# A change to a kernel

A Trainium2 kernel in raw Bass. Each change is traced through the code before it is run; then its result is given, and at the end why.

## The inputs

From the reference program:

~~~python
D_MODEL = 1024
BATCH = 1
SEQ = 512
DEPTH = 2
GRID_W = 64
D_MIX = D_MODEL
ATTN_WIDTH = D_MIX // 2
SSD_WIDTH = D_MIX - ATTN_WIDTH
HEAD_DIM = 64
N_Q_HEADS = ATTN_WIDTH // HEAD_DIM
N_KV_HEADS = 2
KV_WIDTH = N_KV_HEADS * HEAD_DIM
Q_BLOCK = 128
ROPE_THETA = 10000.0
ROPE_AXIS_DIM = HEAD_DIM // 2
SSD_HEAD_DIM = 64
SSD_HEADS = SSD_WIDTH // SSD_HEAD_DIM
SSD_GROUPS = 2
D_STATE = 128
D_CONV = 5
CONV_PAD = D_CONV // 2
CHUNK = 128
CONV_CH = SSD_WIDTH + 2 * SSD_GROUPS * D_STATE
DT_MIN = 0.001
DT_MAX = 0.1
D_IN_PROJ = ATTN_WIDTH + 2 * KV_WIDTH + SSD_WIDTH + CONV_CH + 2 * SSD_HEADS
D_FF = -(-8 * D_MODEL // (3 * 256)) * 256
EPS = 1e-6
DEPTH_2 = 1
HG_HEADS = 8
HG_HEAD_DIM = 128
HG_WIDTH = HG_HEADS * HG_HEAD_DIM
HG_CHUNK = 64
LRU_WIDTH = D_MODEL
LRU_HEADS = 8
LRU_HEAD_DIM = LRU_WIDTH // LRU_HEADS
LRU_CONV = 4
LRU_C = 8.0
CONV_WIDTH = D_MODEL
CONV_KERNEL = 31
N_BRANCH = 3
D_FF_2 = 2816
_first_inputs = second_inputs
_narrow_inputs = second_inputs
def setup_inputs(seed=0):
    out = dict(first_inputs(seed))
    for name, value in second_inputs(seed + 1).items():
        if name != "x":
            out[name + "_2"] = value
    return out
def setup_inputs(seed=0):
    import zlib
    import numpy as np
    out = dict(_drawn_inputs(seed))
    spreads = {}
    factors = {'q_norm_w': 8.0,
     'k_norm_w': 8.0,
     'cv_dw_b_2': 3.15,
     'cv_ln_g_2': 5.155,
     'cv_ln_b_2': 5.108}
    for name, (base, spread) in spreads.items():
        noise = np.random.default_rng([zlib.crc32(name.encode()), seed]).standard_normal(out[name].shape)
        drawn = base * np.exp(spread * noise) if base else spread * noise
        out[name] = __import__('jax').numpy.asarray(drawn.astype(out[name].dtype))
    for name, factor in factors.items():
        out[name] = (out[name] * factor).astype(out[name].dtype)
    return out
~~~

## The kernel

This version passes the check below. Parts that the changes do not touch are left out, as marked.

~~~python
import numpy as np
import concourse.bass as bass
from concourse import mybir
F32 = mybir.dt.float32
F32R = mybir.dt.float32r
U8 = mybir.dt.uint8
ALU = mybir.AluOpType
ACT = mybir.ActivationFunctionType
AX = mybir.AxisListType.X
P = 128
T = 512
D = 1024
# ... lines 13 to 16 left out
RAW = 4
SPL = 4
LOOK = 3
SLOT = 1024
# ... lines 21 to 27 stand in the diff
LAST = len(LEVELS) + 2
TAPS = 31
MIX_PART = {"hf": 1024, "hq": 0, "hg": 3072, "ca": 6144, "cb": 7168}
MIX_ORDER = [(what, j + i) for j in range(0, 6, 2) for group in (("hf",), ("hq",), ("hg",), ("ca", "cb")) for i in range(2) for what in group]
MIX_ORDER += [(what, j) for group in (("hf", "hq", "hg"), ("ca", "cb")) for j in (6, 7) for what in group]
# ... lines 33 to 39 left out
ADD_FFN = (1, 3, 4, 6)
# ... lines 41 to 43 left out
TOKEN_NORM = (0, 2, 6)
GROUP = {
# ... lines 46 to 53 stand in the diff
    **dict.fromkeys(["shi", "sq", "hsq", "rsq", "rosq", "csq", "sv"], "square"),
    **dict.fromkeys(["root", "hroot", "rroot", "roroot", "croot"], "rooted"),
    **dict.fromkeys(["hlo", "flo", "ylo", "yls", "sslo", "tlo", "tlob"], "xlow"),
    **dict.fromkeys(["hhi", "fhi", "yhi", "yhs", "sshi", "thi", "thib"], "xhigh"),
# ... lines 58 to 73 left out
        for part, down in zip(PARTS, DOWN):
# ... lines 75 to 80 left out
        for part, down in zip(PARTS, DOWN):
# ... lines 82 to 112 left out
def columns():
# ... lines 114 to 119 left out
    for name, k in (("fnorm", 8), ("nf1", 8), ("nmix2", 8), ("bin", 88), ("lb", 8), ("hgn", 1), ("lcw", 32),
                    ("lcb", 8), ("lgb", 16), ("lam", 8), ("cvw", 8 * TAPS), ("cvb", 8), ("cvg", 8), ("cvn", 8),
                    ("nf2", 8), ("nfin", 8), ("eps", 1), ("eps5", 1), ("one", 1),
                    ("row0", 1), ("row1", 1)):
        at[name] = n
        n += k
# ... lines 126 to 132 stand in the diff
    "dve_macc dve_cacc dve_max dve_merge dve_mul dve_nrm dve_own dve_pick dve_runb pe_run dve_rf dve_rf0 "
    "dve_rcs dve_root5 dve_rope dve_ry dve_scale dve_stadd dve_tap dve_ulo dve_w dve_w45 dve_xbt dve_xc dve_xd dve_xlow dve_xscale "
    "dve_xtd pool_ya dve_yl dve_yv dve_yz dve_zout pe_cums pe_dec pe_gates pe_lp pe_off pe_ones pe_pv pe_qk pe_prod "
    "pe_ro pe_sc pe_half pe_slot pe_st pe_token pe_turn pe_yb pe_yt act_ytc pool_sac pe_far pe_near dve_up dve_tots dve_warm dve_rolo act_dt act_qhigh dve_qlow "
).split()
TIMES = {
# ... lines 139 to 168 left out
    "up": (("dve", 0.46316),), "pick": (("dve", 0.38827),), "spread": (("act", 0.61122),), "half": (("act", 1.2432),),
    "ry": (("dve", 1.2117),), "ylo": (("dve", 0.6499),), "tap": (("dve", 0.75),), "xbt": (("dve", 1.6509),),
    "ldecay": (("act", 0.59921),), "lclip": (("dve", 1.8772),), "llog": (("act", 0.33339),), "ldiff": (("dve", 1.5808),),
# ... lines 172 to 178 stand in the diff
DELAY = {"v": 0.38043, "zsilu": 0.77358, "pace1": 0.37491, "pace2": 6.0781, "turned": 0.81963, "sums": 0.30369, "ss": 1.401,
         "hsum": 0.075925, "picked": 0.55886, "lru": 5.6906, "sq": 0.27228, "third": 0.17664, "merged": 0.20081, "until": 0.087442}
# ... lines 181 to 183 left out
FUNCTIONS = {
    **dict.fromkeys("root hroot hsq rroot dta ex dexp gsq exp small rln dd eb roroot ldecay llog lmult croot".split(), LOG_EXP),
    **dict.fromkeys("silu zsilu xsilu cvsilu qsilu gsilu".split(), "silu"),
    **dict.fromkeys("fk qsig gsig cbsig gact bsig".split(), "sigmoid"),
# ... lines 188 to 197 stand in the diff
class Order:
    def __init__(self):
        self.slots = plan()
# ... lines 201 to 204 left out
        self.bank, self.after = {}, {}
# ... lines 206 to 208 left out
        self.used = 0
        self.slot_of, self.final, self.low, self.rhs, self.token = {}, {}, {}, {}, {}
        self.first, self.pair_of, self.product_end, self.products = {}, {}, {}, 0
        self.halved = set()
# ... lines 213 to 216 left out
    def add(self, *step):
        group = GROUP.get(step[0], step[0])
        self.count[group] = self.n[step] = self.count.get(group, 0) + 1
        self.steps.append(step)
        t = self.now
        if FUNCTIONS.get(step[0], self.functions) != self.functions:
            self.functions = FUNCTIONS[step[0]]
            self.engine_end["act"] += 1.28
        for engine, us in TIMES.get(step[0], ()):
            t = self.engine_end[engine] = max(t, self.engine_end[engine]) + us
            if engine == "pe":
                self.now = t
            t += HANDOVER
        self.end[step] = t
        return step
# ... lines 232 to 235 left out
        self.bank[key], self.after[key] = b, self.emptied[b]
    def free(self, key, *evictions):
        b = self.bank[key]
        self.held.discard(b)
        self.emptied[b] = list(evictions)
        self.bank_end[b] = max(self.end[step] for _, step in evictions)
# ... lines 242 to 245 left out
    def advance(self, look=LOOK):
        while self.next_split < min(self.next_slot + look, self.used + SPL, len(self.slots)):
            k = self.next_split
            if k - RAW in self.pair_of and not self.summed(self.pair_of[k - RAW]):
                break
# ... lines 251 to 257 stand in the diff
        self.load()
    def slot(self, name, i, r0, c0):
# ... lines 260 to 269 left out
    def spawn(self, chain):
        self.chains.append([self.now, chain])
# ... lines 272 to 303 left out
    def until(self, *steps):
        while any(self.end.get(s, self.now + 1) > self.now for s in steps):
            yield 0.1
    def added(self, *steps):
        while any(s not in self.n for s in steps):
            yield 0.1
# ... lines 310 to 445 left out
        for pair in SEVEN[f]:
# ... lines 447 to 456 left out
        for part, rows in zip(PARTS, DOWN):
# ... lines 458 to 493 left out
    def seven(self, f, gate, up, i, up0, j):
# ... lines 495 to 497 left out
        slots = self.slot(gate, i, 0, j * P), self.slot(up, i, 0, up0 + j * P)
# ... lines 499 to 524 left out
    def combined(self, f):
        yield self.add("sv", f)
        for k in range(4):
            if k < 3:
                done = self.add("ss", f, k)
            else:
                done = self.add("sd", f)
            yield done
            yield self.add("sshi", f, k)
            self.add("sslo", f, k)
# ... lines 535 to 553 stand in the diff
        p = ("out", ADD_FFN[f], j)
        self.rhs[p] = ("F", f)
# ... lines 556 to 565 left out
        for r in PARTS[-1]:
            _, i, nr = self.slot_of[p, r]
# ... lines 568 to 674 left out
    def to_tokens(self, l):
# ... lines 676 to 679 left out
        for i in range(2):
            self.take(("xT", l, i), "side")
            last = self.add("xT", l, i)
# ... lines 683 to 853 left out
    def recurrences(self, *pair):
# ... lines 855 to 859 left out
        for k in range(len(LEVELS) + 1):
            if k > 0:
                for i in pair:
                    up = self.add("up", i, k)
# ... lines 864 to 867 left out
            for i in pair:
                last = self.add("lp", i, k)
# ... lines 870 to 947 left out
    def lru_in(self, j):
# ... lines 949 to 953 left out
        self.spawn(self.lru(j))
        self.product(("lg", j), ("H", 6), "w_in_mix_2", 0, 5120 + j * P)
        self.spawn(self.lru_gate(j))
    def lru_gate(self, j):
# ... lines 958 to 964 stand in the diff
    def lru(self, j):
        if j < 2:
            yield from self.until(("ylo", 7))
# ... lines 968 to 976 left out
        for i in range(2):
            self.take(("gates", j, i), "side")
        yield self.add("gates", j)
        if j > 0:
            yield from self.added(("yl", j - 1))
        gact = self.add("gact", j)
        for i in range(2):
            self.free(("gates", j, i), ("act_gact", gact))
        self.add("ldecay", j)
        yield gact
        yield self.add("lclip", j)
        yield self.add("llog", j)
        yield self.add("ldiff", j)
# ... lines 990 to 1053 left out
    def block2(self):
# ... lines 1055 to 1081 left out
            self.free(("hq", j), ("act_qsilu", self.add("qsilu", j)))
        def last_gate(j):
# ... lines 1084 to 1090 stand in the diff
        taken = {"hf": first_gate, "hq": queries, "hg": last_gate, "ca": conv_value, "cb": self.conv_gate}
        for what, j in MIX_ORDER:
            self.product((what, j), ("H", 6), m, 0, MIX_PART[what] + j * P)
            self.spawn(taken[what](j))
# ... lines 1095 to 1145 left out
        for _ in range(2):
# ... lines 1147 to 1153 left out
def build(nc, xkeep, stream, xin, vecs, consts, masks, limits, rope, hbias, gates, out):
# ... lines 1155 to 1166 left out
    WR = sb("WR", 16, [RAW, SLOT])
# ... lines 1168 to 1172 left out
    MSF = sb("MSF", 164, [len(LEVELS), 64])
# ... lines 1174 to 1197 left out
    TS = sb("TS", 206, [2, 3, T])
    WS = sb("WS", 48, [SPL, SLOT])
# ... lines 1200 to 1202 left out
    RQ = sb("RQ", 0, [4, T])
    ROT = sb("ROT", 148, [2, T])
    COS = sb("COS", 152, [T])
    SIN = sb("SIN", 154, [T])
    Z = sb("Z", 156, [CH, T])
    XBC = sb("XBC", 164, [DT, T])
# ... lines 1209 to 1216 left out
    DTR = sb("DTR", 206.25, [CH, 16])
# ... lines 1218 to 1226 left out
    SD = sb("SD", 130, [7, CH, 16])
# ... lines 1228 to 1243 left out
    GB = sb("GB", 12, [2, T])
    YL = sb("YL", 0, [DT, T])
# ... lines 1246 to 1251 left out
    SGA = sb("SGA", 152, [2, T])
# ... lines 1253 to 1255 left out
    HB = sb("HB", 132, [D])
    CU = sb("CU", 164, [DT, T])
    VH = sb("VH", 180, [CH, D])
    MG = sb("MG", 180, [DT, T])
    SOF = sb("SOF", 204, [768])
    LX = sb("LX", 196, [2, T])
    GG = sb("GG", 200, [2, T])
# ... lines 1263 to 1265 left out
    GI = sb("GI", 78, [T])
# ... lines 1267 to 1271 left out
    PS = [nc.alloc_psum_tensor(f"PS{i}", [P, 512], F32) for i in range(8)]
    IDN, ONES, BONES, TRIF, TRIB, UP, LOW = (CON[:, i, :] for i in range(7))
# ... lines 1274 to 1282 stand in the diff
    PRS = (PR[:, 0, :], PR[:, 1, :], SGB[:, 1, :], RQ[:, 3, :], RQ[:, 0, :])
    NORM_COLUMN = (at["nmix", 0], at["nffn", 0], at["nmix", 1], at["nffn", 1], at["fnorm"], at["nf1"], at["nmix2"], at["nf2"], at["nfin"])
    offset = [0]
    for _, _, _, nr, _, ncol in o.slots:
# ... lines 1287 to 1298 left out
    def slot_tiles(k):
        part = slice(0, o.slots[k][3] * o.slots[k][5])
        return WR[:, k % RAW, part], WHI[:, k % SPL, part], WLO[:, k % SPL, part]
    def weights(k):
        size = o.slots[k][3] * o.slots[k][5]
        hi, lo = WHI[:, k % SPL, 0:size], WLO[:, k % SPL, 0:size]
# ... lines 1305 to 1310 stand in the diff
        b = SEVEN[f].index(j) % 2
        return (x[:, b, :, :].rearrange("p u c -> p (u c)") for x in (TS, THI, TLO))
    def block_weights(f, j, u):
        k_gate, k_up = o.slot_of["seven", f, j]
# ... lines 1315 to 1342 left out
    def halves(l, t):
        src = RQ[:, (2 + t) % 4, :]
# ... lines 1345 to 1359 left out
        def wait_ge(self, sem, value):
            if self.passed.get(id(sem), 0) < value:
                self.passed[id(sem)] = value
                self.engine.wait_ge(sem, value)
# ... lines 1364 to 1387 left out
    def tensor_engine(e):
# ... lines 1389 to 1396 left out
        for _ in range(3):
            e.matmul(PS[7][:, :], WARM[:, 0:P], WARM[:, :], start=True, stop=True)
        for step in o.steps:
# ... lines 1400 to 1438 left out
            elif kind == "srow":
                f, j, u, r = a
                bank, half, fresh = PRODUCTS[u]
                k_gate, k_up = o.slot_of["seven", f, j]
# ... lines 1443 to 1542 left out
            elif kind == "hrow":
                p, r, h = a
                k, i, nr = o.slot_of[p, r]
                out, part = PS[o.bank[*p, h]], HALVES[h]
# ... lines 1547 to 1696 left out
            elif kind == "lp":
# ... lines 1698 to 1706 left out
                if k < len(LEVELS):
                    for c in range(CH):
                        for b in (0, 64):
                            block = slice(c * P + b, c * P + b + 64)
# ... lines 1711 to 1767 left out
    def scalar_engine(e):
        q = Waits(e)
        own = [0]
        def settle(instruction):
            own[0] += 1
            instruction.then_inc(S["act_own"], 1)
            q.wait_ge(S["act_own"], own[0])
# ... lines 1775 to 1780 left out
        for step in o.steps:
# ... lines 1782 to 1786 left out
            if kind == "high":
                k, = a
                raw, hi, lo = slot_tiles(k)
                q.wait_ge(s_w[k % RAW], 16 * (k // RAW + 1))
                if k >= SPL:
                    q.wait_ge(S["pe_slot"], k - SPL + 1)
                if k in o.halved:
                    hi, raw = hi[:, T:2 * T], raw[:, T:2 * T]
                e.copy(hi, raw).then_inc(S["act_high"], 1)
# ... lines 1796 to 1804 left out
            elif kind == "sshi":
                f, k = a
                q.wait_ge(S["dve_scale"], n["ss", f, k] if k < 3 else n["sd", f])
# ... lines 1808 to 1812 left out
            elif kind == "thi":
                f, j = a
                total, hi, _ = sums(f, j)
                q.wait_ge(S["dve_scale"], n["tsum", f, j])
                e.copy(hi, total).then_inc(S["act_xhigh"], 1)
# ... lines 1818 to 1824 stand in the diff
                q.wait_ge(S["pe_prod"], o.product_end[f, j, 2 * k])
                if k == 0 and two_before(f, j) is not None:
                    q.wait_ge(S["dve_gs"], n["ww", f, two_before(f, j)])
                bank = PS[o.bank["seven", f, j, 2 * k]]
                e.copy(bank[:, HALVES[1]] if k else first(f, j), bank[:, HALVES[0]]).then_inc(S["act_uhi"], 1)
            elif kind == "uhi":
# ... lines 1831 to 1834 left out
                e.activation(HHI[:, j, :], X[:, j, :], ACT.Copy, scale=norm_weight(m, j)).then_inc(S["act_uhi"], 1)
# ... lines 1836 to 1852 left out
            elif kind == "root":
# ... lines 1854 to 1856 left out
                total = PS[o.bank["sum", m, 0]][:, :]
# ... lines 1858 to 1952 left out
            elif kind == "qhi":
# ... lines 1954 to 1957 left out
                for src, high, low in halves(l, t):
                    last = e.copy(high, src)
# ... lines 1960 to 2041 left out
            elif kind == "small":
# ... lines 2043 to 2045 left out
                e.activation(SMT[:, 1, :], SMT[:, 1, :], ACT.Exp, scale=-1.0).then_inc(S["act_chain"], 1)
                q.wait_ge(S["dve_chain"], 7)
                e.activation(SMT[:, 3, :], SMT[:, 2, :], ACT.Ln).then_inc(S["act_chain"], 1)
            elif kind == "fk":
                j, = a
                p = j % 2
                if j == 0:
                    q.wait_ge(s_spill, 48)
                if j >= 2:
                    q.wait_ge(S["dve_up"], n["up", j - 2, LAST])
# ... lines 2056 to 2058 left out
                e.activation(KB[:, p, :], PS[o.bank["hf", j]][:, :], ACT.Sigmoid, bias=NEGB[:, j:j + 1], scale=-1.0).then_inc(S["act_fk"], 1)
            elif kind == "qsilu":
# ... lines 2061 to 2064 left out
                e.activation(QB[:, j % 2, :], PS[o.bank["hq", j]][:, :], ACT.Silu, bias=vec("bin", j)).then_inc(S["act_qsilu"], 1)
            elif kind == "ca":
                j, = a
                done(q, ("ca", j))
                e.activation(CU[:, j, :], PS[o.bank["ca", j]][:, :], ACT.Identity, bias=vec("bin", 48 + j)).then_inc(S["act_ca"], 1)
            elif kind == "gsilu":
                j, = a
# ... lines 2072 to 2078 stand in the diff
                if j >= 2:
                    q.wait_ge(S["dve_cu"], n["cu", j - 2])
                e.activation(SGA[:, j % 2, :], PS[o.bank["cb", j]][:, :], ACT.Sigmoid, bias=vec("bin", 56 + j)).then_inc(S["act_cbsig"], 1)
# ... lines 2082 to 2126 left out
            elif kind == "cv0":
# ... lines 2128 to 2131 left out
                e.activation(CVA[:, j % 2, :], CU[:, j, :], ACT.Identity, bias=vec("cvb", j),
                             scale=vec("cvw", 8 * (TAPS - 1) + j)).then_inc(S["act_cv0"], 1)
# ... lines 2134 to 2137 left out
            elif kind == "lx":
# ... lines 2139 to 2142 left out
                e.activation(LX[:, j % 2, :], PS[o.bank["lx", j]][:, :], ACT.Identity, bias=vec("bin", 32 + j)).then_inc(S["act_lx"], 1)
            elif kind == "gelu":
                j, = a
# ... lines 2146 to 2152 stand in the diff
                if j >= 2:
                    q.wait_ge(S["dve_gi"], n["lclip", j - 2])
                else:
                    q.wait_ge(S["dve_xlow"], n["ylo", 7])
                e.activation(XBS[j % 2][:, :], LX[:, j % 2, :], ACT.Identity, bias=vec("lcb", j), scale=vec("lcw", 24 + j)).then_inc(S["act_xb0"], 1)
            elif kind == "gact":
                j, = a
                q.wait_ge(S["pe_gates"], n["gates", j])
                if j > 0:
                    q.wait_ge(S["dve_yl"], n["yl", j - 1])
                settle(e.activation(GR[:, :], PS[o.bank["gates", j, 0]][:, :], ACT.Sigmoid, bias=vec("lgb", j)))
                e.activation(GI[:, :], PS[o.bank["gates", j, 1]][:, :], ACT.Sigmoid, bias=vec("lgb", 8 + j)).then_inc(S["act_gact"], 1)
                e.activation(GT[:, :], GR[:, :], ACT.Tanh, scale=C8[:, j:j + 1]).then_inc(S["act_tanh"], 1)
            elif kind == "ldecay":
                j, = a
                e.activation(GA[:, :], GR[:, :], ACT.Exp, scale=C8[:, j:j + 1])
            elif kind == "llog":
# ... lines 2170 to 2172 left out
                e.activation(GT[:, :], GT[:, :], ACT.Ln, bias=vec("one"), scale=-1.0).then_inc(S["act_gln"], 1)
            elif kind == "lmult":
                j, = a
                q.wait_ge(S["dve_gd"], n["ldiff", j])
                e.activation(GM[:, :], GM[:, :], ACT.Exp, scale=0.5).then_inc(S["act_gm"], 1)
            elif kind == "bsig":
# ... lines 2179 to 2187 left out
                e.activation(dst, PS[o.bank["bg", x, j]][:, :], ACT.Sigmoid, bias=vec("bin", 64 + 8 * x + j)).then_inc(S["act_bsig"], 1)
            elif kind == "yhs":
                x, j = a
                if x == 1:
                    src = YL[:, j, :]
                    q.wait_ge(S["dve_yl"], n["yl", j])
                    done(q, ("br", 0, 7))
                elif x == 2:
                    src = CU[:, j, :]
                    done(q, ("br", 1, 7))
                    q.wait_ge(S["act_cvsilu"], n["cvsilu", j])
                else:
                    src = MG[:, j, :]
# ... lines 2201 to 2219 left out
    def vector_engine(e):
# ... lines 2221 to 2223 left out
        def settle(instruction):
            own[0] += 1
            instruction.then_inc(S["dve_own"], 1)
            q.wait_ge(S["dve_own"], own[0])
        q.wait_ge(s_head, 16)
        for step in o.steps:
# ... lines 2230 to 2237 left out
            elif kind == "ss":
# ... lines 2239 to 2243 left out
                if k > 0:
                    q.wait_ge(S["dve_scale"], n["ss", f, k - 1])
# ... lines 2246 to 2252 left out
                t.then_inc(S["dve_scale"], 1)
            elif kind == "sd":
                f, = a
                q.wait_ge(S["dve_scale"], n["ss", f, 0])
                e.tensor_tensor(SV[:, :, :], X[:, 0:4, HALVES[1]], X[:, 0:4, HALVES[0]], ALU.subtract).then_inc(S["dve_scale"], 1)
            elif kind == "sslo":
                f, k = a
                q.wait_ge(S["act_xhigh"], n["sshi", f, k])
                e.tensor_tensor(SLO[:, k, :, :].rearrange("p r t -> p (r t)"), combination(f, k),
                                SHI[:, k, :, :].rearrange("p r t -> p (r t)").bitcast(F32), ALU.subtract).then_inc(S["dve_xlow"], 1)
            elif kind == "tsum":
                f, j = a
                k_gate, k_up = o.slot_of["seven", f, j]
                (gate, _, _), (up, _, _) = slot_tiles(k_gate), slot_tiles(k_up)
                for k in (k_gate, k_up):
                    q.wait_ge(s_w[k % RAW], 16 * (k // RAW + 1))
                used = two_before(f, j)
                if used is None:
                    q.wait_ge(S["dve_xlow"], n["sslo", f, 3])
# ... lines 2272 to 2286 stand in the diff
                q.wait_ge(S["act_xhigh"], n["thi", f, j])
                e.tensor_tensor(lo, total, hi.bitcast(F32), ALU.subtract).then_inc(S["dve_xlow"], 1)
            elif kind == "tlob":
                f, j = a
                k = o.slot_of["seven", f, j][1]
                _, hi, lo = slot_tiles(k)
                q.wait_ge(S["act_xhigh"], n["thib", f, j])
                e.tensor_tensor(lo[:, 0:T], WS[:, k % SPL, 0:T], hi[:, 0:T].bitcast(F32), ALU.subtract).then_inc(S["dve_xlow"], 1)
            elif kind == "pd":
                f, j = a
                q.wait_ge(S["act_uhi"], n["snap", f, j, 0])
                q.wait_ge(S["pe_prod"], o.product_end[f, j, 1])
                q.wait_ge(S["dve_xlow"], n["flo", f, j - 2])
                e.tensor_tensor(HF[:, j % 2, HALVES[0]], PS[o.bank["seven", f, j, 1]][:, HALVES[0]], first(f, j), ALU.subtract
                                ).then_inc(S["dve_gs"], 1)
            elif kind == "ww":
                f, j = a
                q.wait_ge(S["pe_prod"], o.product_end[f, j, 5])
                settle(e.tensor_tensor(HF[:, j % 2, HALVES[1]], PS[o.bank["seven", f, j, 1]][:, HALVES[0]], first(f, j), ALU.subtract))
                bank = PS[o.bank["seven", f, j, 0]]
                e.tensor_tensor(bank[:, HALVES[1]], bank[:, HALVES[1]], HF[:, j % 2, HALVES[1]], ALU.subtract).then_inc(S["dve_gs"], 1)
            elif kind == "gs" and a[1] in SEVEN[a[0]]:
# ... lines 2309 to 2313 left out
                e.tensor_tensor(SQ[:, j % 2, :], PS[o.bank["seven", f, j, 0]][:, :], RS[:, :], ALU.mult).then_inc(S["dve_gs"], 1)
# ... lines 2315 to 2318 left out
                e.tensor_tensor(HF[:, j % 2, :], PS[o.bank["seven", f, j, 2]][:, :], HF[:, j % 2, :], ALU.add).then_inc(S["dve_gs"], 1)
# ... lines 2320 to 2330 left out
                settle(e.tensor_tensor(HF[:, 0, :], PS[o.bank["part", f, j]][:, :], RS[:, :], ALU.mult))
# ... lines 2332 to 2373 left out
                e.scalar_tensor_tensor(HF[:, j % 2, :], X[:, j, :], norm_weight(m, j), RS[:, :], ALU.mult, ALU.mult).then_inc(S["dve_scale"], 1)
# ... lines 2375 to 2386 left out
                e.tensor_tensor(HLO[:, j, :], HF[:, j % 2, :], HHI[:, j, :].bitcast(F32), ALU.subtract).then_inc(S["dve_xlow"], 1)
# ... lines 2388 to 2393 left out
                e.tensor_tensor(SQ[:, j % 2, :], PS[o.bank["gate", f, j]][:, :], RS[:, :], ALU.mult).then_inc(S["dve_gs"], 1)
# ... lines 2395 to 2400 left out
                e.tensor_tensor(HF[:, j % 2, :], SQ[:, j % 2, :], PS[o.bank["up", f, j]][:, :], ALU.mult).then_inc(S["dve_mul"], 1)
# ... lines 2402 to 2404 left out
                e.tensor_tensor(FLO[:, j % PART, :], HF[:, j % 2, :], FHI[:, j % PART, :].bitcast(F32), ALU.subtract).then_inc(S["dve_xlow"], 1)
# ... lines 2406 to 2417 left out
            elif kind == "hadd":
                h, = a
                part, p = HALVES[h], ("out", ADD_FFN[-1], DT - 1)
# ... lines 2421 to 2430 left out
            elif kind == "hscale":
                h, j = a
                part = HALVES[h]
                q.wait_ge(S["act_rooted"], n["hroot", h])
                if j == DT - 1:
                    q.wait_ge(S["dve_add"], n["hadd", h])
# ... lines 2437 to 2440 left out
            elif kind == "qns":
                l, = a
                q.wait_ge(s_con, 32)
                settle(e.tensor_scalar(QNS[:, :], col(l, "qn", 0, 2), 0.125, None, ALU.mult))
            elif kind == "conv":
                l, j = a
                q.wait_ge(S["act_conv0"], n["conv0", l, j])
                acc, src = XBC[:, j, :], PS[o.bank["xbc", l, j]]
# ... lines 2449 to 2455 left out
            elif kind == "dt":
# ... lines 2457 to 2460 left out
                    t = e.scalar_tensor_tensor(DTR[:, c, :], DTR[:, c, :], RSC[:, c:c + 1],
                                               col(l, "dtb", 0, 16), ALU.mult, ALU.add)
# ... lines 2463 to 2469 stand in the diff
                    q.wait_ge(S["dve_rope"], n["rope", l, t - 1])
                w = QNS if t else col(l, "kn", 0, 2)
                e.scalar_tensor_tensor(SGB[:, 2, :], RQ[:, (2 + t) % 4, :], w[:, 0:1], COS[:, :], ALU.mult, ALU.mult)
                e.scalar_tensor_tensor(SGB[:, 3, :], ROT[:, t % 2, :], w[:, 1:2], SIN[:, :], ALU.mult, ALU.mult).then_inc(S["dve_rcs"], 1)
# ... lines 2474 to 2480 left out
            elif kind == "qlo":
                l, t = a
                q.wait_ge(S["act_qhigh"], n["qhi", l, t])
                for src, high, low in halves(l, t):
                    last = e.tensor_tensor(low, src, high.bitcast(F32), ALU.subtract)
                last.then_inc(S["dve_qlow"], 1)
# ... lines 2487 to 2490 left out
            elif kind == "dta":
                l, = a
                x0, sd = DTR[:, :, :], [SD[:, i, :, :] for i in range(7)]
                q.wait_ge(S["dve_dt"], n["dt", l])
                settle(e.tensor_scalar(sd[0], x0, -1.0, None, ALU.mult))
                e.tensor_tensor(sd[0], sd[0], x0, ALU.max).then_inc(S["dve_chain"], 1)
                q.wait_ge(S["act_chain"], 3 * l + 1)
                e.tensor_scalar(sd[2], sd[1], 1.0, None, ALU.add).then_inc(S["dve_chain"], 1)
# ... lines 2499 to 2608 left out
            elif kind == "nrm":
                l, u = a
                k = 2 * u % 8
                q.wait_ge(S["act_exp"], n["exp", l, 2 * u + 1])
# ... lines 2613 to 2619 left out
            elif kind == "small":
                s = [SMT[:, i, :] for i in range(4)]
                lg, lam = vec("lb", 0, 8), vec("lam", 0, 8)
                e.tensor_tensor(s[0], lg, lg, ALU.subtract).then_inc(S["dve_chain"], 1)
# ... lines 2624 to 2628 left out
                e.tensor_scalar(NEGB[:, :], vec("bin", 8, 8), -1.0, None, ALU.mult)
# ... lines 2630 to 2637 left out
                settle(e.tensor_tensor(s[3], s[3], s[2], ALU.add))
                settle(e.tensor_scalar(s[0], s[0], 0.0, None, ALU.max))
# ... lines 2640 to 2646 stand in the diff
                done_chunk(q, ("hv", g), c)
                q.wait_ge(S["act_rooted"], n["root", 6])
                e.scalar_tensor_tensor(VH[:, c, 512 * g:512 * g + 512], PS[o.bank["hv", g, c]][:, :], RSC[:, c:c + 1],
                                       HB[:, 512 * g:512 * g + 512], ALU.mult, ALU.add).then_inc(S["dve_hv"], 1)
# ... lines 2651 to 2655 left out
            elif kind == "rf":
                j, = a
                f, k = FB[:, j % 2, :], KB[:, j % 2, :]
                q.wait_ge(S["act_fk"], n["fk", j])
# ... lines 2660 to 2670 left out
            elif kind == "up":
# ... lines 2672 to 2677 left out
                elif k < LAST:
                    h = 2 ** (k - 2)
                    q.wait_ge(S["dve_tots"], n["tots", j])
                    q.wait_ge(S["dve_up"], n["up", j, k - 1])
# ... lines 2682 to 2685 left out
                else:
                    total = totals(j, P)
                    q.wait_ge(S["pe_near"], n["near", j])
                    e.tensor_scalar(qk[:, 3 * P:T], qk[:, 3 * P:T], total[:, 2:3], None, ALU.mult)
                    e.tensor_scalar(kk[:, 0:P], kk[:, 0:P], total[:, 1:2], None, ALU.mult).then_inc(S["dve_up"], 1)
# ... lines 2691 to 2698 left out
                e.copy_predicated(SAD[:, j % 2, :, :], MSK[:, k, :].unsqueeze(1).to_broadcast([P, CH, 64]),
                                  PS[o.bank["lp", j, k]][:, 0:64 * CH].rearrange("p (c t) -> p c t", c=CH)).then_inc(S["dve_pick"], 1)
# ... lines 2701 to 2707 stand in the diff
                e.tensor_tensor(HF[:, 0, :], HF[:, 0, :], GB[:, j % 2, :], ALU.mult).then_inc(S["dve_ry"], 1)
            elif kind == "ylo":
                j, = a
                q.wait_ge(S["act_xhigh"], n["yhi", j])
                e.tensor_tensor(YLO[:, j, :], HF[:, 0, :], YHI[:, j, :].bitcast(F32), ALU.subtract).then_inc(S["dve_xlow"], 1)
# ... lines 2713 to 2730 left out
            elif kind == "lclip":
                j, = a
                q.wait_ge(S["act_tanh"], n["gact", j])
                e.tensor_scalar(GT[:, :], GT[:, :], -2.0 * TINY, None, ALU.min).then_inc(S["dve_gt"], 1)
                e.tensor_tensor(GI[:, :], GI[:, :], XBS[j % 2][:, :], ALU.mult).then_inc(S["dve_gi"], 1)
            elif kind == "ldiff":
                j, = a
                q.wait_ge(S["act_gln"], n["llog", j])
                e.tensor_tensor(GM[:, :], GM[:, :], GT[:, :], ALU.subtract).then_inc(S["dve_gd"], 1)
            elif kind == "lscan":
                j, = a
                q.wait_ge(S["act_gm"], n["lmult", j])
                q.wait_ge(S["dve_gi"], n["lclip", j])
                settle(e.tensor_tensor(GI[:, :], GI[:, :], GM[:, :], ALU.mult))
# ... lines 2745 to 2751 stand in the diff
                gate = SGA[:, j % 2, :] if x < 2 else third_gate(j)
                got = PS[o.bank["br", x, j]][:, :]
                q.wait_ge(S["act_bsig"], n["bsig", x, j])
                done(q, ("br", x, j))
                if x == 0:
                    e.tensor_tensor(MG[:, j, :], gate, got, ALU.mult).then_inc(S["dve_merge"], 1)
                else:
                    settle(e.tensor_tensor(gate, gate, got, ALU.mult))
                    q.wait_ge(S["dve_merge"], n["merge", x - 1, j])
                    e.tensor_tensor(MG[:, j, :], MG[:, j, :], gate, ALU.add).then_inc(S["dve_merge"], 1)
            elif kind == "yls":
                x, j = a
                src = (YL, CU, MG)[x - 1][:, j, :]
                q.wait_ge(S["act_xhigh"], n["yhs", x, j])
                lo, hi = (MLO, MHI) if x == 3 else (YLO, YHI)
                e.tensor_tensor(lo[:, j, :], src, hi[:, j, :].bitcast(F32), ALU.subtract).then_inc(S["dve_xlow"], 1)
# ... lines 2768 to 2791 left out
    def gpsimd_engine(e):
        q = Waits(e)
        for step in o.steps:
            kind, *a = step
            if kind == "spill":
# ... lines 2797 to 2802 stand in the diff
                e.dma_start(LIM[:, :, :], limits).then_inc(s_lim, 16)
            elif kind == "back":
# ... lines 2805 to 2808 left out
                elif j == 0:
                    q.wait_ge(S["dve_xlow"], n["yls", 1, 7])
                e.dma_start(X[:, j, :], xkeep[:, j * T:(j + 1) * T]).then_inc(s_back[j], 16)
            elif kind == "ya":
                l, c = a
                YA = YAS[c % 2]
                q.wait_ge(s_con, 32)
# ... lines 2816 to 2829 left out
    def sync_engine(e):
        q = Waits(e)
        e.dma_start(VEC[:, 0:DT], vecs[:, 0:DT]).then_inc(s_head, 16)
        for step in o.steps:
# ... lines 2834 to 2837 left out
            elif kind == "constants":
                e.dma_start(VEC[:, DT:nvec], vecs[:, DT:nvec]).then_inc(s_con, 16)
                e.dma_start(CON[:, :, :], consts).then_inc(s_con, 16)
            elif kind == "load":
                k, = a
# ... lines 2843 to 2858 stand in the diff
                if t > 1:
                    q.wait_ge(S["dve_rope"], n["rope", l, t - 2])
# ... lines 2861 to 2863 left out
            elif kind == "kdup":
                l, = a
                q.wait_ge(S["dve_qlow"], n["qlo", l, 0])
                for keys in KDS:
                    e.dma_start(keys[64:P, 0, :].bitcast(F32), keys[0:64, 0, :].bitcast(F32)).then_inc(s_keys, 16)
# ... lines 2869 to 2876 stand in the diff
                    q.wait_ge(S["dve_up"], n["up", 6, LAST])
                else:
                    q.wait_ge(S["pe_gates"], n["gates", j - 2])
                e.dma_start(GW[:, j % 2, :], gates[j, :, :]).then_inc(s_gw[j % 2], 16)
            elif kind == "hstore":
                h, j = a
                q.wait_ge(S["dve_xscale"], n["hscale", h, j + 1])
                e.dma_start(out.rearrange("p (j t) -> p j t", j=DT)[:, j:j + 2, HALVES[h]], X[:, j:j + 2, HALVES[h]]).then_inc(s_out, 16)
        q.wait_ge(s_out, 16 * DT)
# ... lines 2886 to 2892 left out
def shape_constants():
# ... lines 2894 to 2897 left out
    masks = [b == u] + [(b // (2 * h) == u // (2 * h)) & (b % (2 * h) < h) & (u % (2 * h) >= h) for h in LEVELS[:-1]]
    masks = np.stack(masks, 1).astype(np.float32)
# ... lines 2900 to 2913 left out
    rope = np.concatenate([np.cos(ang), sign * np.sin(ang)], 1).astype(np.float32)
    return consts.astype(np.float32), masks, limits, rope
def kernel(**inputs):
# ... lines 2917 to 2929 left out
    stream = np.concatenate(pieces)
# ... lines 2931 to 2960 left out
    hbias = np.ascontiguousarray(np.broadcast_to(a["b_in_mix_2"][0, 2048:3072][None, :], (P, D)))
    gates = np.ascontiguousarray(a["lru_gate_w_2"][0].transpose(1, 2, 0, 3).reshape(8, P, 256))
    consts, masks, limits, rope = shape_constants()
# ... lines 2964 to 2975 left out
~~~

## The check

Each version is built for the chip and then run in the instruction-level simulator with its race detector on. The run must end, and the outputs must be finite and agree with the reference within bounds. A version can fail by a data race, a semaphore race, a deadlock, NaN or inf, wrong values, a read of memory that it has not written, or a refusal by the build. The simulator fills memory that was never written with NaN and refuses most reads of bytes that still belong to an earlier tile. The race detector takes semaphore waits and drains, with what follows from them, as order. Queue order serves between TensorE's matmuls and transposes, except in the row-tile case below; on another engine it does not order a compute instruction's write after an earlier compute instruction's read, whatever the distance. It also counts as data races, when nothing orders them, two engines on one PSUM bank and 32-partition quadrant, reads included; two matmuls from different row tiles of one tiling mode into one bank and quadrant; and two Pool instructions in which different Q7 cores both read or both write the same 16 partitions, the cores being counted from each operand's start partition. A wait on an engine's compute instruction covers its earlier compute instructions. Most reads of SBUF or PSUM bytes last written under another tensor's name are refused, padding included.

## Change 1, to the kernel above

~~~diff
--- before.py
+++ after.py
@@ -21,7 +21,7 @@
 PARTS = (range(0, 11), range(11, 22))
 PART = 11
 DOWN = (((0, 6), (6, 5)), ((11, 6), (17, 5)))
-SEVEN = {f: ((5, 6, 8) if f != 2 else (7,)) + (9, 10, 11, 12, 14, 15, 17, 18, 20, 21) for f in range(4)}
+SEVEN = {f: (*range(5 if f != 2 else 8, 15), 16, 17, 18, 20, 21) for f in range(4)}
 PRODUCTS = ((0, 0, True), (1, 0, True), (2, 0, True), (0, 1, False), (0, 0, False), (1, 0, False), (2, 0, False))
 HALVES = (slice(0, T // 2), slice(T // 2, T))
 LEVELS = (1, 2, 4, 8, 16, 32, 64)
@@ -46,8 +46,9 @@
     **dict.fromkeys(["xT", "bT", "zT", "pT"], "turn"),
     **dict.fromkeys(["add", "hadd", "padd"], "add"),
     **dict.fromkeys(["uhi", "snap"], "uhi"),
+    **dict.fromkeys(["gelu", "gsilu"], "gate"),
     **dict.fromkeys(["gs", "pd", "ww", "cc"], "gs"),
-    **dict.fromkeys(["scale", "ss", "sd", "tsum", "tsumb"], "scale"),
+    **dict.fromkeys(["scale", "ss", "sd", "tsum"], "scale"),
     **dict.fromkeys(["xscale", "hscale"], "xscale"),
     **dict.fromkeys(["sum", "hsum", "rmm", "romm", "cmm", "mean"], "ones"),
     **dict.fromkeys(["acc", "slo"], "acc"),
@@ -126,7 +127,7 @@
     return at, n
 SIGNALS = (
     "act_bsig act_bt act_ca act_cbsig act_chain act_conv0 act_cv0 act_cvout act_cvsilu act_dexp act_half act_spread "
-    "act_ex act_exp act_fk act_gact act_gelu act_gln act_gm act_gsilu act_gsq act_high act_lx "
+    "act_ex act_exp act_fk act_gact act_gate act_gln act_gm act_gsq act_high act_lx "
     "act_mu act_prs act_own act_pt act_qsilu act_raw act_root5 act_rooted act_silu act_sof act_square act_tanh act_v act_xb0 "
     "act_xhigh act_uhi act_xsilu act_xta act_yv act_yz act_zsilu dve_acc dve_add dve_cen dve_chain dve_conv dve_cscale "
     "dve_cu dve_da dve_dt dve_gd dve_gi dve_goff dve_gs dve_gt dve_gyb dve_hv dve_low dve_mask "
@@ -172,7 +173,7 @@
     "lmult": (("act", 0.62954),), "lscan": (("dve", 1.732),), "yl": (("dve", 0.46665),), "merge": (("dve", 1.9494),),
     "hrow": (("pe", 0.28709),), "srow": (("pe", 0.36),), "snap": (("act", 0.4),), "pd": (("dve", 0.45),), "ww": (("dve", 1.0),),
     "cc": (("dve", 0.69),), "sv": (("act", 1.4),), "ss": (("dve", 1.8),), "sd": (("dve", 1.25), ("act", 1.4)), "sshi": (("act", 1.03),),
-    "sslo": (("dve", 1.23),), "tsum": (("dve", 2.2),), "thi": (("act", 1.45),), "tlo": (("dve", 1.75),), "tsumb": (("dve", 0.7),), "thib": (("act", 0.55),), "tlob": (("dve", 0.7),), "padd": (("dve", 2.5532),), "hadd": (("dve", 0.48237),), "hsq": (("act", 0.63007),), "hsum": (("pe", 0.51453),),
+    "sslo": (("dve", 1.23),), "tsum": (("dve", 1.45),), "tget": (("pool", 2.5),), "tadd": (("pool", 0.5),), "thi": (("act", 1.45),), "tlo": (("dve", 1.75),), "thib": (("act", 0.55),), "tlob": (("dve", 0.7),), "padd": (("dve", 2.5532),), "hadd": (("dve", 0.48237),), "hsq": (("act", 0.63007),), "hsum": (("pe", 0.51453),),
     "hroot": (("act", 1.5269),), "hscale": (("dve", 0.75962),), "yls": (("dve", 0.24215),), "cen": (("dve", 1.2194),),
     "cscale": (("dve", 0.59131),),
 }
@@ -188,10 +189,12 @@
     "gelu": "gelu",
 }
 AHEAD = 1.409
+ADDING = 3.0
 PR_OF = [i % 3 if i < 8 else (3, 4, 2, 0, 1)[(i - 8) % 5] for i in range(4 * NH)]
 PR_BEFORE = {i: max(k for k in range(i) if PR_OF[k] == PR_OF[i]) for i in range(4 * NH) if PR_OF[i] in PR_OF[:i]}
 TOKEN_BLOCKS = (((0, 0), (1, 0), (2, 0), (3, 0)), ((0, 1), (0, 2), (0, 3), (1, 1)),
                 ((1, 2), (1, 3), (2, 1), (3, 1)), ((2, 2), (3, 2), (2, 3), (3, 3)))
+PAIR_COUNT = {p: i for i, p in enumerate((f, j) for f in SEVEN for j in SEVEN[f])}
 def two_before(f, j):
     i = SEVEN[f].index(j)
     return SEVEN[f][i - 2] if i >= 2 else None
@@ -251,7 +254,7 @@
             self.next_split += 1
             self.spawn(self.split(k, self.add("high", k)))
     def summed(self, pair):
-        return ("tsumb", *pair) in self.n
+        return ("tsum", *pair) in self.n
     def split(self, k, high):
         yield from self.until(high)
         self.low[k] = self.add("low", k)
@@ -535,19 +538,29 @@
     def weight_sums(self, f, j):
         yield from self.added(("sslo", f, 3))
         last = max(k for k, pair in self.pair_of.items() if pair == (f, j))
+        used = two_before(f, j)
+        if used is not None:
+            yield from self.added(("srow", f, used, 2, 3))
+            yield from self.until(("srow", f, used, 2, 3))
+        self.add("tget", f, j, 0)
+        yield self.add("tadd", f, j, 0)
+        self.spawn(self.last_sum(f, j, last))
+        yield ADDING
         while last - RAW not in self.low:
             yield 0.1
-        used = two_before(f, j)
         if used is not None:
             yield from self.added(("srow", f, used, 3, 3))
             yield from self.until(("srow", f, used, 3, 3))
         yield self.add("tsum", f, j)
+        self.advance()
         yield self.add("thi", f, j)
         self.add("tlo", f, j)
+    def last_sum(self, f, j, last):
         while self.used + SPL <= last:
             yield 0.1
-        yield self.add("tsumb", f, j)
-        self.advance()
+        self.add("tget", f, j, 1)
+        yield self.add("tadd", f, j, 1)
+        yield ADDING
         yield self.add("thib", f, j)
         self.add("tlob", f, j)
     def last_tile(self, f, down, i, j):
@@ -958,7 +971,7 @@
         if j >= 2:
             yield from self.added(("yl", j - 2))
         yield 0.0
-        self.free(("lg", j), ("act_gelu", self.add("gelu", j)))
+        self.free(("lg", j), ("act_gate", self.add("gelu", j)))
     def gate_weights(self, j):
         yield from self.added(("up", 6, LAST) if j < 2 else ("gates", j - 2))
         self.add("gwload", j)
@@ -1084,7 +1097,7 @@
             if j >= 2:
                 yield from self.added(("ry", j - 2))
             yield 0.0
-            self.free(("hg", j), ("act_gsilu", self.add("gsilu", j)))
+            self.free(("hg", j), ("act_gate", self.add("gsilu", j)))
         def conv_value(j):
             yield 0.0
             self.free(("ca", j), ("act_ca", self.add("ca", j)))
@@ -1274,9 +1287,10 @@
     def vec(name, i=0, n=1):
         return VEC[:, at[name] + i:at[name] + i + n]
     S = {name: nc.alloc_semaphore(name) for name in SIGNALS}
-    s_head, s_con, s_rope, s_hb, s_out, s_spill, s_lim, s_keys = (nc.alloc_semaphore(x) for x in ("s_head", "s_con", "s_rope", "s_hb", "s_out", "s_spill", "s_lim", "s_keys"))
+    s_head, s_con, s_tables, s_out, s_spill, s_lim, s_keys = (nc.alloc_semaphore(x) for x in ("s_head", "s_con", "s_tables", "s_out", "s_spill", "s_lim", "s_keys"))
     s_turn = [nc.alloc_semaphore(f"s_turn{i}") for i in range(2)]
     s_x = [nc.alloc_semaphore(f"s_x{i}") for i in range(DT)]
+    s_sum = [nc.alloc_semaphore(f"s_sum{i}") for i in range(2)]
     s_back = [nc.alloc_semaphore(f"s_back{i}") for i in range(DT)]
     s_gw = [nc.alloc_semaphore(f"s_gw{i}") for i in range(2)]
     s_w = [nc.alloc_semaphore(f"s_w{i}") for i in range(RAW)]
@@ -1305,6 +1319,11 @@
         return (x.rearrange("p (r c) -> p r c", r=o.slots[k][3]) for x in (hi, lo))
     def combination(f, k):
         return SUMS[k][:, :, :].rearrange("p r t -> p (r t)")
+    def weights_from(k):
+        size = o.slots[k][3] * o.slots[k][5]
+        return stream[offset[k]:offset[k] + P * size].rearrange("(p n) -> p n", p=P)
+    def added(q, f, j, i):
+        q.wait_ge(s_sum[i], 32 * PAIR_COUNT[f, j] + 32)
     def first(f, j):
         return P1[SEVEN[f].index(j) % 2][:, :]
     def sums(f, j):
@@ -1818,7 +1837,7 @@
             elif kind == "thib":
                 f, j = a
                 k = o.slot_of["seven", f, j][1]
-                q.wait_ge(S["dve_scale"], n["tsumb", f, j])
+                added(q, f, j, 1)
                 e.copy(WHI[:, k % SPL, 0:T], WS[:, k % SPL, 0:T]).then_inc(S["act_xhigh"], 1)
             elif kind == "snap":
                 f, j, k = a
@@ -2072,7 +2091,7 @@
                 done(q, ("hg", j))
                 if j >= 2:
                     q.wait_ge(S["dve_ry"], n["ry", j - 2])
-                e.activation(GB[:, j % 2, :], PS[o.bank["hg", j]][:, :], ACT.Silu, bias=vec("bin", 24 + j)).then_inc(S["act_gsilu"], 1)
+                e.activation(GB[:, j % 2, :], PS[o.bank["hg", j]][:, :], ACT.Silu, bias=vec("bin", 24 + j)).then_inc(S["act_gate"], 1)
             elif kind == "cbsig":
                 j, = a
                 done(q, ("cb", j))
@@ -2146,7 +2165,7 @@
                 if j >= 2:
                     q.wait_ge(S["dve_yl"], n["yl", j - 2])
                 done(q, ("lg", j))
-                e.activation(GG[:, j % 2, :], PS[o.bank["lg", j]][:, :], ACT.Gelu_apprx_tanh, bias=vec("bin", 40 + j)).then_inc(S["act_gelu"], 1)
+                e.activation(GG[:, j % 2, :], PS[o.bank["lg", j]][:, :], ACT.Gelu_apprx_tanh, bias=vec("bin", 40 + j)).then_inc(S["act_gate"], 1)
             elif kind == "xb0":
                 j, = a
                 q.wait_ge(S["act_lx"], n["lx", j])
@@ -2272,15 +2291,9 @@
                 else:
                     q.wait_ge(S["pe_prod"], o.product_end[f, used, 3])
                 t1, t2, t4 = (TS[:, SEVEN[f].index(j) % 2, i, :] for i in range(3))
-                settle(e.tensor_tensor(t1, gate[:, 0:T], up[:, 0:T], ALU.add))
+                added(q, f, j, 0)
                 settle(e.tensor_tensor(t2, t1, up[:, T:2 * T], ALU.add))
                 e.tensor_tensor(t4, t2, gate[:, T:2 * T], ALU.add).then_inc(S["dve_scale"], 1)
-            elif kind == "tsumb":
-                f, j = a
-                k = o.slot_of["seven", f, j][1]
-                up, _, _ = slot_tiles(k)
-                q.wait_ge(S["pe_slot"], k - SPL + 1)
-                e.tensor_tensor(WS[:, k % SPL, 0:T], up[:, 0:T], up[:, T:2 * T], ALU.add).then_inc(S["dve_scale"], 1)
             elif kind == "tlo":
                 f, j = a
                 total, hi, lo = sums(f, j)
@@ -2463,7 +2476,7 @@
                 t.then_inc(S["dve_dt"], 1)
             elif kind == "rcs":
                 l, t = a
-                q.wait_ge(s_rope, 32 * (l + 1))
+                q.wait_ge(s_tables, 32 * (l + 1))
                 q.wait_ge(S["act_raw"], n["raw", l, 2 + t])
                 q.wait_ge(s_turn[t % 2], 64 * ((3 - t % 2) * l + t // 2 + 1))
                 if t > 0:
@@ -2640,7 +2653,7 @@
                 settle(e.tensor_tensor(s[3], s[3], s[0], ALU.add))
                 settle(e.tensor_scalar(C8[:, :], s[3], -8.0, None, ALU.mult))
             elif kind == "masks":
-                q.wait_ge(s_hb, 32)
+                q.wait_ge(s_tables, 96)
                 settle(e.tensor_copy(MSK[:, :, :], MSF[:, :, :]))
             elif kind == "hv":
                 g, c = a
@@ -2701,7 +2714,7 @@
             elif kind == "ry":
                 j, = a
                 q.wait_ge(S["act_rooted"], n["roroot", j])
-                q.wait_ge(S["act_gsilu"], n["gsilu", j])
+                q.wait_ge(S["act_gate"], n["gsilu", j])
                 if j > 0:
                     q.wait_ge(S["dve_xlow"], n["ylo", j - 1])
                 settle(e.scalar_tensor_tensor(HF[:, 0, :], PS[o.bank["ro", j]][:, :], vec("hgn"), RS[:, :], ALU.mult, ALU.mult))
@@ -2745,7 +2758,7 @@
                 settle(e.tensor_tensor_scan(GR[:, :], GA[:, :], GI[:, :], 0.0, ALU.mult, ALU.add))
             elif kind == "yl":
                 j, = a
-                q.wait_ge(S["act_gelu"], n["gelu", j])
+                q.wait_ge(S["act_gate"], n["gelu", j])
                 e.tensor_tensor(YL[:, j, :], GG[:, j % 2, :], GR[:, :], ALU.mult).then_inc(S["dve_yl"], 1)
             elif kind == "merge":
                 x, j = a
@@ -2797,6 +2810,24 @@
                 for done_x in o.x[step]:
                     x_ready(q, done_x)
                 e.dma_start(xkeep, X[:, :, :].rearrange("p a b -> p (a b)")).then_inc(s_spill, 16)
+            elif kind in ("tget", "tadd"):
+                f, j, i = a
+                k_gate, k_up = o.slot_of["seven", f, j]
+                total = WS[:, k_up % SPL, 0:T] if i else TS[:, SEVEN[f].index(j) % 2, 0, :]
+                if kind == "tadd":
+                    q.wait_ge(s_sum[i], 32 * PAIR_COUNT[f, j] + 16)
+                    block = weights_from(k_up)[:, T:2 * T] if i else weights_from(k_gate)[:, 0:T]
+                    e.dma_start(total, block, accum_op=ALU.add).then_inc(s_sum[i], 16)
+                else:
+                    if i == 1:
+                        q.wait_ge(S["pe_slot"], k_up - SPL + 1)
+                    elif two_before(f, j) is None:
+                        q.wait_ge(S["dve_xlow"], n["sslo", f, 3])
+                    else:
+                        q.wait_ge(S["pe_prod"], o.product_end[f, two_before(f, j), 2])
+                    if PAIR_COUNT[f, j]:
+                        q.wait_ge(s_sum[i], 32 * PAIR_COUNT[f, j])
+                    e.dma_start(total, weights_from(k_up)[:, 0:T]).then_inc(s_sum[i], 16)
             elif kind == "limits":
                 l, = a
                 q.wait_ge(S["dve_rope"], n["rope", l, 4])
@@ -2843,16 +2874,16 @@
                 if k >= RAW:
                     q.wait_ge(S["dve_low"], n[o.low[k - RAW]])
                     if k - RAW in o.pair_of:
-                        q.wait_ge(S["dve_scale"], n[("tsumb", *o.pair_of[k - RAW])])
+                        q.wait_ge(S["dve_scale"], n[("tsum", *o.pair_of[k - RAW])])
                 size = o.slots[k][3] * o.slots[k][5]
-                src = stream[offset[k]:offset[k] + P * size].rearrange("(p n) -> p n", p=P)
-                e.dma_start(WR[:, k % RAW, 0:size], src).then_inc(s_w[k % RAW], 16)
+                part = slice(T if k in o.halved else 0, size)
+                e.dma_start(WR[:, k % RAW, part], weights_from(k)[:, part]).then_inc(s_w[k % RAW], 16)
             elif kind == "tables":
                 l, = a
                 if l > 0:
                     q.wait_ge(S["pe_slot"], o.final["out", 1, 7] + 1)
-                e.dma_start(COS[:, :], rope[:, 0:T]).then_inc(s_rope, 16)
-                e.dma_start(SIN[:, :], rope[:, T:2 * T]).then_inc(s_rope, 16)
+                e.dma_start(COS[:, :], rope[:, 0:T]).then_inc(s_tables, 16)
+                e.dma_start(SIN[:, :], rope[:, T:2 * T]).then_inc(s_tables, 16)
             elif kind == "swap":
                 l, t = a
                 q.wait_ge(S["act_raw"], n["raw", l, 2 + t])
@@ -2869,8 +2900,8 @@
                     e.dma_start(keys[0:64, 1, :].bitcast(F32), keys[64:P, 1, :].bitcast(F32)).then_inc(s_keys, 16)
             elif kind == "vectors":
                 q.wait_ge(S["pe_slot"], o.final["out", 4, 7] + 1)
-                e.dma_start(HB[:, :], hbias).then_inc(s_hb, 16)
-                e.dma_start(MSF[:, :, :], masks).then_inc(s_hb, 16)
+                e.dma_start(HB[:, :], hbias).then_inc(s_tables, 16)
+                e.dma_start(MSF[:, :, :], masks).then_inc(s_tables, 16)
             elif kind == "gwload":
                 j, = a
                 if j < 2:
~~~

### Trace

1. Hunks in order:
 - `SEVEN`: 15 pairs for f≠2, 12 for f=2.
 - `GROUP`: `gelu` and `gsilu` join "gate"; `tsumb` goes. `SIGNALS`: `act_gate` replaces two names.
 - `TIMES`: `tget`, `tadd` on "pool".
 - `ADDING`, `PAIR_COUNT`: new.
 - `summed`: looks at `tsum`.
 - `weight_sums` is split, with a new `last_sum`.
 - Semaphores: `s_tables` replaces `s_rope` and `s_hb`; `s_sum[0..1]` is new.
 - `weights_from`, `added`: new helpers.
 - `thib`, `tsum`: wait on `s_sum`; the DVE's t1 add and `tsumb` are removed.
 - Pool: DMA copy and DMA accumulate into TS t1 (i=0) and WS (i=1).
 - SP: the load waits on `tsum`, and a halved slot loads only columns T:2T.

2. Pair lists. For f=0: 5..14, 16, 17, 18, 20, 21, so 10+5=15. f=2: 8..14 plus five =12. PAIR_COUNT runs f=0: 0..14, f=1: 15..29, f=2: 30..41, f=3: 42..56. TS, P1 use index parity and HF uses j parity. Does a run of ten neighbours break `pd`? It waits on `n["flo", f, j - 2]`, which frees HF half j%2; the old list already had 8..12 in a row. `snap` waits on `ww` of `two_before`. Both rules scale with any run length.

3. Arithmetic. i=0: `tget` brings up[:,0:T] and `tadd` adds gate[:,0:T], which is the old t1. i=1: up[:,0:T] plus up[:,T:2T], the old `tsumb`. The slot row is 1024 = 2T, so both slices are inside. The DRAM view is the one that the load used. Same sums, same fp32.

4. Legality. An accumulating DMA must be issued from GpSimd, as the Trainium skill's DMA page says; it is `e.dma_start(..., accum_op=ALU.add)` on the Pool queue. TS and WS are used without a bitcast where F32R tensors take one, so they read as F32, and no cast arises. Each destination element is named once.

5. Accumulate after copy. That page warns that two DMAs on a queue are not ordered and that an accumulate loses a write landing in between. For pair c: `tget` waits 32c, adds 16; `tadd` waits 32c+16, adds 16; consumers wait 32c+32. c=0: 0, 16, 32. c=1: 32, 48, 64. c=56: 1792, 1808, 1824. Each DMA is issued only after the full count of the previous one on that semaphore, so no value can be met by a different mix of increments. DVE (`tsum`) and ACT (`thib`) both wait on the total.

6. Do pairs come onto Pool in PAIR_COUNT order? If c=1 came first, Pool would wait for 32 with c=0 behind it. Chain c waits on `srow` of c−2, which is monotone; the first two of each f are both released by `("sslo", f, 3)`, so spawn order decides. The spawning lines are left out; the printed `for pair in SEVEN[f]` is ascending. `tget` and `tadd` are added with no yield between. For i=1, `used + SPL <= last` frees pairs by ascending slot. No inversion is visible.

7. t1's write-after-read. The old DVE write waited for `product_end[f, used, 3]`; the new DMA waits only for product 2. Does the earlier point still cover ACT `thi` and DVE `tlo`, which read TS? The old wait made all three sums free after product 3, so of products 0..3 at least two use sums and complete by product 2. `thi` → `act_xhigh` → `tlo` → `dve_xlow` → PE is a chain of waits, and `tlo` covers all three sums in one instruction, so a product using them follows all TS readers. The earlier `tsum` read of t1 precedes `thi`. Remaining question: might TLO share bytes with TS, with t1 the sum of product 3? The TLO declaration and `srow` operands are left out; printed lines show no such overlap. t2, t4 and THI still follow product 3 through `tsum`.

8. First two pairs of f. `tget` waits on `dve_xlow` for `sslo` 3, which itself waits on `sshi`; this covers earlier DVE and ACT work. The old t1 write took the same wait, plus `s_w`, which concerned its operands in WR. The DMA reads DRAM instead. Closed by `q.wait_ge(S["dve_xlow"], n["sslo", f, 3])`.

9. WS. `tget` i=1 takes the removed `tsumb` wait, `pe_slot` ≥ k_up−SPL+1. Slot k_up−4's WS readers (`thib`, `tlob`) precede its matmuls. With k_up<4 the value is ≤0 and `Waits` skips it, as nothing preceded. `low` of a halved slot concerns T:2T by the pattern of `high`; WS is read under its own name.

10. Halved load. Who still reads WR[:,k,0:T] of an up slot? Old readers: t1 add and `tsumb`, both gone. `high` takes `raw[:, T:2 * T]`; `tsum` takes up and gate at T:2T. `low` is left out, but its hi half would have had no `high` value in 0:T. Gate slots are loaded whole unless halved, and `tsum` needs only T:2T of them. No stale or NaN read is visible.

11. WR reuse. The load of k waits on `dve_low` of k−RAW and on `tsum`, now the only sum step that reads the raw tiles; its increment is on the t4 instruction, after a settled t2. `summed` holds the `high` step of k behind `tsum`, and `advance()` follows it.

12. `act_gate`. Both kinds increment it on ACT in list order; `n` counts by group, and `ry`, `yl` and both `free` calls use the new name. Any old name in left-out lines cannot be told.

13. `s_tables`. l=0: 32; l=1: 64; `vectors`: 96, which `masks` awaits. Can an l=1 increment meet the l=0 wait? `tables` l=1 follows `pe_slot` of out 1,7, which needs every l=0 rope; `vectors` follows out 4,7, after l=1. Ordered.

14. Deadlock. The new waits of `tget`, `tadd`, `tsum` and `thib` name a step added earlier in the list: `srow` 2 before `tget`, `tadd` before `tsum` and `thib`, the used slot before i=1. In-order queues following one list cannot form a cycle from such waits. Semaphores: two names fewer, two more.

15. Weighing: no fault follows from the printed lines. The riskiest new access is the Pool DMA into t1 after product 2 only; `q.wait_ge(S["pe_prod"], o.product_end[f, two_before(f, j), 2])` closes it for the TS readers, with step 7's left-out aliasing and step 6's spawn order as remaining doubts. The forecast is a pass.

Verdict before the run: it passes the check (chance of passing: 75 in 100).

### Result

The version passed the check.

## Why change 1 passed

A near version deadlocked:

~~~text
DeadlockException: Deadlock detected!
simulate(): machine quiescent with 25 timeline(s) still parked — deadlock:
  core 0 I-13585: parked on SemWait { wait: SyncWait { sync_type: semaphore, id: 183, ant_name: Some("dve_xbt"), wait_mode: sem_ge_imm, wait_value: Some(3), wait_reg: None }, receive_overhead_ns: 12 }
  core 0 I-22303: parked on SemWait { wait: SyncWait { sync_type: semaphore, id: 133, ant_name: Some("act_tanh"), wait_mode: sem_ge_imm, wait_value: Some(3), wait_reg: None }, receive_overhead_ns: 7 }
[cut]
~~~

From that version to this one (the hunks that bear on the fault; 7 others are left out):

~~~diff
--- before.py
+++ after.py
@@ -47,5 +47,5 @@
     **dict.fromkeys(["add", "hadd", "padd"], "add"),
     **dict.fromkeys(["uhi", "snap"], "uhi"),
-    **dict.fromkeys(["gelu", "gact"], "unit"),
+    **dict.fromkeys(["gelu", "gsilu"], "gate"),
     **dict.fromkeys(["gs", "pd", "ww", "cc"], "gs"),
     **dict.fromkeys(["scale", "ss", "sd", "tsum"], "scale"),
@@ -2166,5 +2166,5 @@
                     q.wait_ge(S["dve_yl"], n["yl", j - 2])
                 done(q, ("lg", j))
-                e.activation(GG[:, j % 2, :], PS[o.bank["lg", j]][:, :], ACT.Gelu_apprx_tanh, bias=vec("bin", 40 + j)).then_inc(S["act_unit"], 1)
+                e.activation(GG[:, j % 2, :], PS[o.bank["lg", j]][:, :], ACT.Gelu_apprx_tanh, bias=vec("bin", 40 + j)).then_inc(S["act_gate"], 1)
             elif kind == "xb0":
                 j, = a
@@ -2181,5 +2181,5 @@
                     q.wait_ge(S["dve_yl"], n["yl", j - 1])
                 settle(e.activation(GR[:, :], PS[o.bank["gates", j, 0]][:, :], ACT.Sigmoid, bias=vec("lgb", j)))
-                e.activation(GI[:, :], PS[o.bank["gates", j, 1]][:, :], ACT.Sigmoid, bias=vec("lgb", 8 + j)).then_inc(S["act_unit"], 1)
+                e.activation(GI[:, :], PS[o.bank["gates", j, 1]][:, :], ACT.Sigmoid, bias=vec("lgb", 8 + j)).then_inc(S["act_gact"], 1)
                 e.activation(GT[:, :], GR[:, :], ACT.Tanh, scale=C8[:, j:j + 1]).then_inc(S["act_tanh"], 1)
             elif kind == "ldecay":
~~~

Likeliest break: the merged counter. `add` stores `self.count[group]` in `n[step]`, so one step has one number, drawn from a count shared by its group. That number serves any semaphore waited on through it, and must match what that semaphore counts.

Besides `act_own`, `gact` increments two: `act_gact` on the GI activation and `act_tanh` on the following Tanh. `lclip` does `q.wait_ge(S["act_tanh"], n["gact", j])`. In this version `**dict.fromkeys(["gelu", "gsilu"], "gate")` leaves `gact` as its own group, so `n["gact", j]` counts only `gact` steps, as `act_tanh` does. On printed lines, `gelu` and `gsilu` each increment only `act_gate`, and the printed waits with their counts use it.

The near version had `["gelu", "gact"], "unit"`. `gelu` raised the count but never `act_tanh`. The message shows a wait for `act_tanh` at 3. Likely this is `lclip` 0, with `gelu` 0 and 1 listed first: 2+1=3. `act_tanh` then stands at 1, because `gact` 1 waits for `yl` 0, which stands behind `lclip` 0 on the same queue. The parked `dve_xbt` wait is likely a consequence. The rule comes from the code; the message shows the park. On a chip this unreachable wait would hang too (not run).

The trace in hindsight. The forecast was right. For the risk that the near run exposes, step 12 decides: it matches `act_gate` increments, counts and printed waits. It does not ask whether a regrouped step's number also serves a second semaphore, the question that separates the two versions. Step 14 has the same gap: listing a step earlier does not show that its semaphore reaches the awaited number.

Step 7's "at least two use sums" is a guess, since the `srow` operands are left out. Steps 6, 10 and 12 also leaned on left-out spawning lines, `low` and uses of old names. The pass settles those doubts for the simulator only: no race at t1, no inverted pair order, no stale read of a halved slot, and no old semaphore name that stopped the build or run.

To carry over. When step kinds are merged into one counted group, list each semaphore awaited through those steps' numbers and check that every kind in the group increments it; a second semaphore raised by only one kind can fall short of the merged count, and a wait on it may then never be met.
